# A change to a kernel

A Trainium2 kernel in raw Bass. Each change is traced through the code before it is run; then its result is given, and at the end why.

## The inputs

From the reference program:

~~~python
D_MODEL = 1024
BATCH = 1
SEQ = 128
DEPTH = 1
DEC_BATCH = 1
DEC_SEQ = 512
PAST_LEN = 128
GRID_W = 64
N_HEADS = 8
KV_HEADS = 2
HEAD_DIM = 128
Q_GROUP = N_HEADS // KV_HEADS
ATTN_WIDTH = N_HEADS * HEAD_DIM
KV_WIDTH = KV_HEADS * HEAD_DIM
WINDOW = 128
BLOCK = 128
ROPE_BASE = 10000.0
ROPE_AXIS_FREQS = HEAD_DIM // 4
LRU_WIDTH = 1024
LRU_BLOCKS = 8
LRU_BLOCK_W = LRU_WIDTH // LRU_BLOCKS
LRU_C = 8.0
CONV_W = 4
CONV_PAD_LEFT = 2
PEER_HEADS = 8
N_KEYS = 128
N_EXPERTS = N_KEYS * N_KEYS
PK_DIM = 256
PK_HALF = PK_DIM // 2
PEER_TOPK = 16
PEER_CHUNK = 128
NORM_EPS = 1e-6
NEG_INF = -1e30
IN_COLS = ATTN_WIDTH + 2 * KV_WIDTH + 2 * LRU_WIDTH + 2 * D_MODEL
IN_SPLITS = (ATTN_WIDTH,
             ATTN_WIDTH + KV_WIDTH,
             ATTN_WIDTH + 2 * KV_WIDTH,
             ATTN_WIDTH + 2 * KV_WIDTH + LRU_WIDTH,
             ATTN_WIDTH + 2 * KV_WIDTH + 2 * LRU_WIDTH,
             ATTN_WIDTH + 2 * KV_WIDTH + 2 * LRU_WIDTH + D_MODEL)
~~~

## The kernel

This version passes the check below. Parts that the changes do not touch are left out, as marked.

~~~python
from contextlib import ExitStack
import concourse.bass as bass
from concourse import mybir
ALU = mybir.AluOpType
ACT = mybir.ActivationFunctionType
AX_X = mybir.AxisListType.X
F32 = mybir.dt.float32
U32 = mybir.dt.uint32
P = 128
GELU_C = 0.044715
GELU_S = 0.7978845608028654
NEG_BIG = -3.0e38
class Chain:
    def __init__(self, eng, sem):
        self.eng, self.sem, self.n = eng, sem, 0
# ... lines 16 to 21 left out
    def link(self, ins):
        self.mark(ins)
        self.wait()
def hybrid_step(nc, ins, outs, ada_scratch):
    y_prompt, y_sample, new_k, new_v, new_hf, new_hb = outs
    D = ins["w_in"].shape[1]
    KD = D // P
    HD = ins["cache_k"].shape[-1]
    NKV = ins["cache_k"].shape[-2]
    NH = ins["attn_sink"].shape[-1]
    G = NH // NKV
    KVW = NKV * HD
    LB = ins["lru_w_a"].shape[2]
    HP = ins["peer_keys"].shape[1] * 2
    PH = HP // 2
    NKEY = ins["peer_keys"].shape[3]
    TOPK = 16
    SLOTS = PH * TOPK
# ... lines 40 to 48 left out
    TOK = [ins["x_prompt"].shape[1], ins["x_sample"].shape[1]]
    NT = [n // P for n in TOK]
    CH0 = [0, NT[0]]
    NCH = sum(NT)
# ... lines 53 to 198 left out
    def tile_source(key):
# ... lines 200 to 203 left out
        else:
            ph, what, i = (*key, 0)[:3]
            w_in = ins["w_in"][0]
            w, c = {
                "xr": (w_in, C_XR + i * P), "xg": (w_in, C_XG + i * P),
                "gr": (w_in, C_GR + i * P), "ga": (w_in, C_GA + i * P),
                "k": (w_in, C_K), "v": (w_in, C_V), "q": (w_in, C_Q + i * P),
                "ro": (ins["w_rnn_o"][0], i * P), "ao": (ins["w_attn_o"][0], i * P),
# ... lines 212 to 229 stand in the diff
    for k in range(half):
        steps[2] += [("u", C4, half + k), ("v", C3, 2 * k), ("v", C3, 2 * k + 1)]
    turns = [turn for step in steps for turn in step]
    step_start = [sum(len(step) for step in steps[:i]) for i in range(len(steps))]
    U3, U4, V4 = step_start[1:]
    C3_ROUTED = U3 + SLOTS - 2 * TOPK
# ... lines 236 to 242 stand in the diff
        r = min(open_slots(n), key=lambda q: -1 if holder[q] is None else holder[q])
        slot_of.append(r)
        held_before.append(holder[r])
        holder[r] = n
        fills[r] += 1
        landings.append(16 * fills[r])
    sum_rows = {c: [n for n, (table, c_, k) in enumerate(turns) if table == "v" and c_ == c] for c in (0, C3, C4)}
    finals = [0, C3, C4, *DENSE]
    gelus = [0, C3, C4]
# ... lines 252 to 254 left out
    with ExitStack() as ctx:
        def sb(name, shape, dt=F32):
            return ctx.enter_context(nc.sbuf_tensor(name, shape, dt))
        def sem(name):
            return ctx.enter_context(nc.semaphore(name))
        N1 = TOK[1]
        TILE = KD * TC
        o_h, o_w = 0, 2 * KD * N1
        o_keys = o_w + WR * TILE
        o_mix = o_keys + HP * NKEY
        big = sb("big", [P, o_mix + KD * N1])
# ... lines 266 to 268 left out
        featT = big[:, o_h + KD * N1:o_h + 2 * KD * N1].rearrange("p (k n) -> p k n", k=KD)
        mix_region = big[:, o_mix:o_mix + KD * N1]
# ... lines 271 to 276 left out
        work = sb("work", [P, 12 * N1])
        def wk(i, n=1):
            return work[:, i * N1:(i + n) * N1]
# ... lines 280 to 301 left out
        h2_all = sb("h2_all", [P, NCH, D])
        ada_late = {2: h2_all[0:2, C1 + 1:C1 + 3, :], 5: h2_all[0:2, C1:C1 + 1, :]}
        attn = sb("attn", [P, NKV * (N1 + P) + (NT[1] + 1) * KVW + 2 * N1 + 7 * P])
# ... lines 305 to 311 left out
        ktok = sb("ktok", [P, KVW])
        keysT = big[:, o_keys:o_keys + HP * NKEY].rearrange("p (i n) -> p i n", i=HP)
        ident = sb("ident", [P, P])
        vrows = sb("vrows", [P, P])
        vcols = sb("vcols", [P, P])
# ... lines 317 to 332 left out
        eidx = sb("eidx", [P, NCH, SLOTS], U32)
        gw = sb("gw", [P, NCH, SLOTS])
# ... lines 335 to 338 left out
        sel = sb("sel", [P, 4, SLOTS])
# ... lines 340 to 343 left out
        ring0_more = sb("ring0_more", [P, 2, D])
# ... lines 345 to 349 left out
        cut0 = vrows[:, :]
        assert HP == TOPK and 4 * TOPK * TOPK == D
        ring0 = [h2_all[:, c, :] for c in range(C1 + 1, NCH)] + [ring0_more[:, i, :] for i in range(2)]
        assert len(ring0) == RING0
# ... lines 354 to 379 stand in the diff
        def ps(key):
# ... lines 381 to 386 stand in the diff
        tile_full = [sem(f"tile_full{s}") for s in range(WR)]
        act_chain, dve_chain = sem("act_chain"), sem("dve_chain")
        act_stage, dve_stage, pe_stage = sem("act_stage"), sem("dve_stage"), sem("pe_stage")
        consts_in, vrows_in, kctx_in, bada_in, x_in, rows_in, final_in, lru_in = map(
            sem, ("consts_in", "vrows_in", "kctx_in", "bada_in", "x_in", "rows_in", "final_in", "lru_in"))
        ada_saved, mod_in = sem("ada_saved"), sem("mod_in")
        ident_in, rope_in, latents_in = map(sem, ("ident_in", "rope_in", "latents_in"))
        vcols_ready, silu_half, silu_ready, ada_ready = map(
            sem, ("vcols_ready", "silu_half", "silu_ready", "ada_ready"))
        lam_abs, lam_exp = sem("lam_abs"), sem("lam_exp")
        var_ready, std_ready, xn_ready = map(sem, ("var_ready", "std_ready", "xn_ready"))
        lat_var_ready, lat_std_ready, lat_xn_ready = map(sem, ("lat_var_ready", "lat_std_ready", "lat_xn_ready"))
        xc_ready, sq_ready, cub_ready, gtanh_ready = map(sem, ("xc_ready", "sq_ready", "cub_ready", "gtanh_ready"))
        e2_ready, w_ready, root_ready = map(sem, ("e2_ready", "w_ready", "root_ready"))
# ... lines 401 to 410 left out
        row_in = [sem(f"row_in{r}") for r in range(RING)]
        row0_in = [sem(f"row0_in{r}") for r in range(RING0)]
        slot0_used, sums0_done = sem("slot0_used"), sem("sums0_done")
        row_used = sem("row_used")
# ... lines 415 to 421 stand in the diff
        uT_full, uT_ready, a_full, g_ready, m_ready, v_used = map(
            sem, ("uT_full", "uT_ready", "a_full", "g_ready", "m_ready", "v_used"))
        dots_ready, gt_ready = map(sem, ("dots_ready", "gt_ready"))
        fvar_ready, fstd_ready, y_ready = sem("fvar_ready"), sem("fstd_ready"), sem("y_ready")
# ... lines 426 to 442 left out
        def _(sp_):
# ... lines 444 to 454 left out
            ):
                sp_.dma_start(vrows[r0:r0 + src.shape[0], :], src).then_inc(vrows_in, 16)
            sp_.dma_start(ident[:, :], ins["ident"]).then_inc(ident_in, 16)
            sp_.dma_start(b_ada, ins["b_ada"][0:1, :].partition_broadcast(2).rearrange("p o n -> p (o n)")).then_inc(bada_in, 16)
            def load_tile(key):
# ... lines 460 to 463 left out
                dst = keys_tile if key == ("keys",) else w_tile[slot[key]]
                sp_.dma_start(dst, tile_source(key)).then_inc(tile_full[slot[key]], 16)
# ... lines 466 to 469 left out
            sp_.dma_start(ktok[:, :], ins["cache_k"][0, 0].rearrange("s h d -> s (h d)")).then_inc(kctx_in, 16)
# ... lines 471 to 494 left out
            for ph in PHASES:
                lo = tiles.index((0, "xr", 0)) + 1 if ph == 0 else tiles.index((1, "xr", 0))
                hi = tiles.index((1, "xr", 0)) if ph == 0 else len(tiles)
                for key in tiles[lo:hi]:
# ... lines 499 to 507 left out
                    if key == (1, "xr", 4):
                        sp_.wait_ge(ada_ready, NADA)
                        sp_.dma_start(ada_scratch[:, 5 * D:6 * D], h2_all[0:2, C1, :]).then_inc(ada_saved, 16)
# ... lines 511 to 516 left out
                    if key == (ph, "out", 0):
                        sp_.wait_ge(attn_ready, NKV * sum(NT[:ph + 1]))
# ... lines 519 to 524 left out
                    if key == (0, "ga", 0):
                        sp_.wait_ge(v_ready, 2)
                        sp_.dma_start(new_k[0, 0].rearrange("s h d -> s (h d)"), ktok[:, :]).then_inc(saved, 16)
# ... lines 528 to 532 left out
            def store(i):
                c = finals[i]
                dst = y_prompt[0, c * P:(c + 1) * P, :] if c < NT[0] else y_sample[0, (c - NT[0]) * P:(c - NT[0] + 1) * P, :]
                sp_.wait_ge(y_ready, i + 1)
                sp_.dma_start(dst, x_all[:, c, :]).then_inc(saved, 16)
            def load_u(n):
                if n >= U_BUFS:
                    sp_.wait_ge(uT_full, 2 * (n - U_BUFS + 1))
                sp_.dma_start(u_tile[n % U_BUFS], ins["peer_u"][0, n * P:(n + 1) * P, :]).then_inc(u_in[n % U_BUFS], 16)
            def load_v(n):
                if n >= V_BUFS:
                    sp_.wait_ge(v_used, n - V_BUFS + 1)
                sp_.dma_start(v_tile[n % V_BUFS], ins["peer_v"][0, n * P:(n + 1) * P, :]).then_inc(v_in[n % V_BUFS], 16)
# ... lines 546 to 569 stand in the diff
                    sp_.dma_start(final_row[:, :], ins["final_g"].partition_broadcast(P)).then_inc(final_in, 16)
                if n == NKEY - 20:
                    store(0)
            for i in range(1, NCH):
                store(i)
            sp_.wait_ge(saved, 16 * (4 + NCH))
        @block.tensor
        def _(pe):
# ... lines 578 to 589 left out
            def stage_left():
                stage[0] += 1
                pe.drain().then_inc(pe_stage, 1)
# ... lines 593 to 601 left out
            close_unit(("vcols",), nc.tensor.transpose(u[:, 0:P], vrows[:, :], ident[:, :]))
# ... lines 603 to 824 left out
            def turn_u(n):
                pe.wait_ge(u_in[n % U_BUFS], 16 * (n // U_BUFS + 1))
                last_moved = n - 1 if n < AHEAD_U else n
                if last_moved > 0:
                    pe.wait_ge(uT_ready, 2 * last_moved)
                for k in range(KD):
                    last = nc.tensor.transpose(uT_ps(n)[k // 4][:, (k % 4) * P:(k % 4 + 1) * P],
                                               u_tile[n % U_BUFS][:, k * P:(k + 1) * P], ident[:, :])
                    if k % 4 == 3:
                        last.then_inc(uT_full, 1)
            def products(n):
                pe.wait_ge(uT_ready, 2 * n + 2)
# ... lines 837 to 843 stand in the diff
                pe.wait_ge(v_in[n % V_BUFS], 16 * (n // V_BUFS + 1))
                for i, c in enumerate(DENSE):
                    for h in range(2):
# ... lines 847 to 863 stand in the diff
        def _(dve):
            V = nc.vector
            chain = Chain(dve, dve_chain)
            link, mark = chain.link, chain.mark
# ... lines 868 to 871 left out
            def free(key):
                dve.drain().then_inc(bank_free[bank[key]], 1)
            def end_stage():
                stage[0] += 1
                dve.drain().then_inc(dve_stage, 1)
# ... lines 877 to 893 left out
            dve.drain().then_inc(lam_abs, 1)
# ... lines 895 to 898 left out
            V.tensor_tensor(siluT[:, :], silu_t[:, :], vcols[:, 0:2 * KD], ALU.mult).then_inc(silu_ready, 1)
# ... lines 900 to 914 left out
            def add_bias(n):
# ... lines 916 to 919 left out
                else:
                    at, c = (C1, n - 5 * per_c) if n in ada_topk else (C1 + 1 + (n // per_c - 2), n % per_c)
# ... lines 922 to 933 left out
            link(V.tensor_scalar(mod_a[:, :, :], cols[:, :, 1, :], 1.0, None, ALU.add))
            free(("mod",))
            for ci in range(2):
                link(V.tensor_tensor(mod_a[:, ci, :], mod_a[:, ci, :], vcols[:, V_G:V_G + KD], ALU.mult))
# ... lines 938 to 950 stand in the diff
            def route0(h):
                experts(0, h, h + 1)
                ids(0, h, h + 1)
            def serve(n):
                for _ in range(n):
                    if served[0] is None or served[0] == LEFT0 + SLOTS + FRONT:
                        return
                    if served[0] == LEFT0 + SLOTS and not gelu0[0]:
                        return
                    s_ = served[0] - LEFT0
# ... lines 961 to 965 left out
                    dve.wait_ge(row0_in[r], 16 * (s_ // RING0 + 1))
                    if s_ < SLOTS:
                        V.tensor_tensor_reduce(ring0[r], ring0[r], h2_all[:, 0, :], 1.0, 0.0, ALU.mult, ALU.add,
                                               dots[:, s_:s_ + 1]).then_inc(slot0_used, 1)
# ... lines 970 to 973 left out
                    else:
                        dve.wait_ge(slot0_used, RING0 + s_ - 1)
# ... lines 976 to 978 left out
            def rows(n):
                for turn in range(next_turn[0], next_turn[0] + n):
                    table, c, k = turns[turn]
                    r = slot_of[turn]
                    if table == "u":
                        dve.wait_ge(row_in[r], landings[turn])
                        V.tensor_tensor_reduce(ring[r], ring[r], h2_all[:, c, :], 1.0, 0.0, ALU.mult, ALU.add,
                                               dots[:, k:k + 1]).then_inc(row_used, 1)
                    else:
                        i = sum_rows[c].index(turn)
                        a_ = row_sums[c][i % 2]
                        if i >= 2:
                            dve.wait_ge(row_used, sum_rows[c][i - 2] + 1)
                        dve.wait_ge(row_in[r], landings[turn])
                        if c and i < 2:
                            V.tensor_scalar(a_, ring[r], gw[:, c, k:k + 1], None, ALU.mult).then_inc(row_used, 1)
                        else:
                            V.scalar_tensor_tensor(a_, ring[r], gw[:, c, k:k + 1], a_, ALU.mult, ALU.add).then_inc(row_used, 1)
                next_turn[0] += n
            def gelu_dots(c):
                if c == 0:
                    serve(LEFT0 + SLOTS)
                    dve.wait_ge(slot0_used, RING0 + SLOTS)
# ... lines 1002 to 1005 left out
                dve.drain().then_inc(dots_ready, 1)
                dve.wait_ge(gt_ready, gelus.index(c) + 1)
# ... lines 1008 to 1054 left out
            def places_of_64(c, h0):
                S = slice(h0 * TOPK, (h0 + 2) * TOPK)
# ... lines 1057 to 1064 left out
                first = sel[:, 3, S]
# ... lines 1066 to 1072 left out
            def best_diffs(c):
# ... lines 1074 to 1078 left out
                dve.drain().then_inc(bestdiff, 1)
            def pair_diffs(c, pair):
                h, S = 2 * pair, slice(2 * pair * TOPK, 2 * (pair + 1) * TOPK)
# ... lines 1082 to 1086 left out
                dve.drain().then_inc(bestdiff, 1)
            def pair_weights(c, pair):
                dve.wait_ge(soft_ready, softs.index((c, pair)) + 1)
                h, S = slice(2 * pair, 2 * pair + 2), slice(2 * pair * TOPK, 2 * (pair + 1) * TOPK)
                e = best[:, 1, S].rearrange("p (h k) -> p h k", h=2)
                link(V.tensor_reduce(sred[:, 0, h], e, AX_X, ALU.add))
                link(V.reciprocal(sred[:, 1, h], sred[:, 0, h]))
                link(V.tensor_tensor(gw[:, c, S].rearrange("p (h k) -> p h k", h=2), e,
# ... lines 1095 to 1112 stand in the diff
                link(V.tensor_scalar(pos[:, 2, S], pos[:, 0, S], TOPK - 1, None, ALU.bitwise_and))
                link(V.tensor_copy(sel[:, 0:2, S], pos[:, 1:3, S]))
                link(V.tensor_copy(it_f[:, 2 * h0:2 * h1, :], top_i[:, c - C1, 2 * h0:2 * h1, :] if c else top0_i[:, 2 * h0:2 * h1, :]))
            def expert_side(h0, h1, s, hot=hot):
                nh = h1 - h0
                S = slice(h0 * TOPK, h1 * TOPK)
# ... lines 1119 to 1121 left out
                at = sel[:, s, S].rearrange("p (h k) -> p h k", h=nh)
# ... lines 1123 to 1130 left out
            def ids(c, h0, h1):
                S = slice(h0 * TOPK, h1 * TOPK)
                link(V.scalar_tensor_tensor(sel[:, 0, S], sel[:, 2, S], float(NKEY), sel[:, 3, S], ALU.mult, ALU.add))
                link(V.tensor_copy(eidx[:, c, S], sel[:, 0, S]))
                dve.drain().then_inc(head_ready, h1 - h0)
            def routed(c):
                dve.wait_ge(soft_ready, softs.index(c) + 1)
# ... lines 1138 to 1142 left out
                dve.drain().then_inc(route_ready, 1)
# ... lines 1144 to 1163 left out
            def route(c, pair, between):
                for i in range(4):
                    hp = 4 * pair + i
                    topk(c - C1, hp, late34[:, c - C1 - 2, hp, :])
                    between(i)
                settle(c, pair, between)
            def pair_ids(c, pair):
                h = 2 * pair
# ... lines 1172 to 1178 stand in the diff
                topk(1, hp, late2[:, hp, :])
            dve.wait_ge(x_in, 16)
            dve.wait_ge(consts_in, 32)
            for ph in PHASES:
# ... lines 1183 to 1185 left out
                def norm_latents(t):
# ... lines 1187 to 1189 left out
                    if t == 0:
                        dve.wait_ge(zero_in, 16 * ZEROS)
                    variance(v, x, xn1[t])
                    dve.drain().then_inc(lat_var_ready, 1)
# ... lines 1194 to 1196 left out
                if ph == 0:
                    for t in range(NT[0]):
                        v, x = var1(0, t), x_all[:, t, :]
                        variance(v, x, xn[t % 2])
                        dve.drain().then_inc(var_ready, 1)
# ... lines 1202 to 1212 left out
                def conv(j):
# ... lines 1214 to 1225 left out
                    dve.drain().then_inc(xc_ready, 1)
# ... lines 1227 to 1354 left out
                for t in range(NT[ph]):
# ... lines 1356 to 1364 left out
                    if ph and t == 1:
                        serve(FRONT)
                        dve.wait_ge(slot0_used, RING0 + SLOTS + FRONT)
                    v = var2(ph, t)
                    variance(v, x_all[:, c, :], h2_all[:, c, :])
                    dve.drain().then_inc(var_ready, 1)
# ... lines 1371 to 1373 left out
                    V.tensor_tensor(h2_all[:, c, :], h2_all[:, c, :], shift_row, ALU.add).then_inc(xn_ready, 1)
# ... lines 1375 to 1377 left out
                for hp in range(HP):
# ... lines 1379 to 1397 left out
                    dve.drain().then_inc(topk_done, 1)
# ... lines 1399 to 1407 left out
                if ph == 0:
# ... lines 1409 to 1411 left out
                    dve.drain().then_inc(state_turned, 1)
                    dve.drain().then_inc(slot0_used, RING0)
                    served[0] = 0
                else:
                    search_second(HP - 1)
            def add_dense(c):
                link(V.tensor_tensor(sums_sb[c], sums_sb[c], gf_row[:, 1, :], ALU.mult))
# ... lines 1419 to 1436 stand in the diff
                    weigh(made[0])
                    made[0] += 1
            def rows_beside(n):
                for _ in range(n):
                    rows(1)
                    spent(ROW_US)
            def beside(n_rows):
                def between(i):
# ... lines 1445 to 1450 stand in the diff
                before[0] += 5.0
                pair_diffs(C1 + 1, pair)
# ... lines 1453 to 1463 stand in the diff
            add_sums(0, acc0)
            dve.drain().then_inc(sums0_done, 1)
            route(C3, 3, beside(SPREAD))
            routed(C3)
            for pair in range(PAIRS):
                if pair == PAIRS - 1:
                    dve.wait_ge(final_in, 48)
                    final(0, wk(4, 2))
# ... lines 1472 to 1482 left out
            dve.wait_ge(row_used, len(turns))
# ... lines 1484 to 1493 left out
        def _(act):
# ... lines 1495 to 1499 left out
            def end_stage():
                stage[0] += 1
                act.drain().then_inc(act_stage, 1)
                act.wait_ge(pe_stage, stage[0])
                act.wait_ge(dve_stage, stage[0])
            def run(out, in_, func, **kw):
                return nc.scalar.activation(out, in_, func, **kw)
            u = full(("vcols",))
            chain.link(run(vcols[:, :], u[:, 0:P], ACT.Identity))
            act.drain().then_inc(vcols_ready, 1)
            run(silu_t[:, :], vcols[:, 0:2 * KD], ACT.Tanh, scale=0.5).then_inc(silu_half, 1)
            act.wait_ge(lam_abs, 1)
            run(sp[:, 1, :], sp[:, 0, :], ACT.Exp, scale=-1.0).then_inc(lam_exp, 1)
            act.drain().then_inc(bank_free[bank[("vcols",)]], 1)
# ... lines 1514 to 1516 left out
            act.drain().then_inc(bank_free[bank[("kctx",)]], 1)
            end_stage()
            def soft(c):
                act.wait_ge(bestdiff, softs.index(c) + 1)
                S = slice(0, SLOTS) if c in gelus else slice(c[1] * 2 * TOPK, (c[1] + 1) * 2 * TOPK)
                run(best[:, 1, S], best[:, 1, S], ACT.Exp).then_inc(soft_ready, 1)
# ... lines 1523 to 1528 left out
            for ph in PHASES:
# ... lines 1530 to 1635 left out
                for i, q in enumerate(qs):
# ... lines 1637 to 1639 left out
                    for h in range(G):
                        u = full((ph, "pt", q, h))
                        values_done(act, Q, h)
                        run(pT[h % 2][:, 0:W], u[:, 0:W], ACT.Identity).then_inc(pT_ready[h % 2], 1)
                        act.wait_ge(pT_ready[h % 2], G // 2 * Q + h // 2 + 1)
                        act.drain().then_inc(bank_free[bank[(ph, "pt", q, h)]], 1)
                    if i + 1 < len(qs):
                        exps(i + 1)
                    for j in ([i - 1] if i else []) + ([i] if i == len(qs) - 1 else []):
                        q = qs[j]
                        u = full((ph, "ot", q))
                        run(featT[:, q[1] * G:(q[1] + 1) * G, q[0] * P:(q[0] + 1) * P],
                            u[:, :].rearrange("p (h s) -> p h s", h=G), ACT.Identity).then_inc(attn_ready, 1)
                        act.drain().then_inc(bank_free[bank[(ph, "ot", q)]], 1)
# ... lines 1654 to 1657 left out
                for t in range(NT[ph] + 1):
                    if t < NT[ph]:
                        v = var2(ph, t)
                        act.wait_ge(var_ready, nth(v))
                        run(nrm[:, v, 2:3], nrm[:, v, 1:2], ACT.Sqrt).then_inc(std_ready, 1)
                    if ph == 0 and t == 0:
                        modulate(1, 0)
                    for i in range(2 if t else 0):
                        u = full((ph, "h2", t - 1, i))
                        run(featT[:, 4 * i:4 * i + 4, (t - 1) * P:t * P], u[:, :].rearrange("p (k s) -> p k s", k=4),
                            ACT.Identity).then_inc(bank_free[bank[(ph, "h2", t - 1, i)]], 1)
                end_stage()
                def spread(hp):
                    u = full((ph, "sc", hp))
                    if ph == 0:
                        run(scores0[:, hp, :], u[:, 0:P], ACT.Identity).then_inc(bank_free[bank[(ph, "sc", hp)]], 1)
# ... lines 1674 to 1676 left out
                    run(scores_now[hp % 2], u[:, 0:P], ACT.Identity).then_inc(score_ready, 1)
# ... lines 1678 to 1680 left out
                for hp in range(HP):
# ... lines 1682 to 1686 left out
                    act.drain().then_inc(bank_free[bank[(ph, "pq", hp)]], 1)
                    act.drain().then_inc(pq_ready, 1)
                    if hp:
                        spread(hp - 1)
                    if ph and hp > 4 and hp % 4 == 2:
                        soft((C1, hp // 4 - 1))
                spread(HP - 1)
                if ph:
                    stage[0] += 1
                    act.drain().then_inc(act_stage, 1)
                    act.wait_ge(pe_stage, stage[0])
# ... lines 1698 to 1710 stand in the diff
                        soft(c)
                    elif what == "gelu":
# ... lines 1713 to 1724 stand in the diff
                    gelu(n - 1)
                answer(n)
            gelu(NKEY - 1)
            answer(NKEY)
            act.wait_ge(sums_full, 1)
            for c in DENSE:
                for h in range(2):
                    last = run(sums_sb[c][:, h * 512:(h + 1) * 512], psum[2 * (c % 2) + h][:, :], ACT.Identity)
# ... lines 1733 to 1736 left out
        def _(pool):
            g = nc.gpsimd
            def fetch(table, c, k, dst, landed):
                g.indirect_dma_start(dst, None, ins["peer_" + table][0],
                                     bass.IndirectOffsetOnAxis(ap=eidx[:, c, k:k + 1], axis=0)).then_inc(landed, 16)
# ... lines 1742 to 1752 left out
            pool.wait_ge(slot0_used, RING0 + SLOTS + FRONT)
            def rows(lo, hi):
                for turn in range(lo, hi):
                    table, c, k = turns[turn]
                    r, before = slot_of[turn], held_before[turn]
                    if table == "u" and k % TOPK == 0:
                        pool.wait_ge(head_ready, PH * gelus.index(c) + k // TOPK + 1)
                    if turn == C3_ROUTED:
                        pool.wait_ge(head_ready, PH * 2)
                    if turn == C4_ROUTED:
                        pool.wait_ge(head_ready, PH * 3)
# ... lines 1764 to 1785 stand in the diff
        'peer_v']
_OUTS = [((1, 128, 1024), 'float32'), ((1, 512, 1024), 'float32'), ((1, 1, 128, 2, 128), 'float32'),
         ((1, 1, 128, 2, 128), 'float32'), ((1, 1, 1024), 'float32'), ((1, 1, 1024), 'float32')]
def _constants(np, tokens, head_dim, block, grid_w, topk):
    freqs = head_dim // 4
    rows = tokens // grid_w
    row = np.repeat(np.arange(rows, dtype=np.float32), grid_w)
    col = np.tile(np.arange(grid_w, dtype=np.float32), rows)
# ... lines 1794 to 1797 left out
    before = np.where(k >= q, 0.0, -1e30).astype(np.float32)
    after = np.where(k <= q, 0.0, -1e30).astype(np.float32)
# ... lines 1800 to 1806 left out
def kernel(**inputs):
# ... lines 1808 to 1815 left out
    for name, a in given.items():
        arrays[f"in_{name}_dram"] = a
        ins[name] = nc.dram_tensor(f"in_{name}_dram", a.shape, _mybir.dt.from_np(a.dtype), kind="ExternalInput").ap()
# ... lines 1819 to 1825 left out
~~~

## The check

Each version is built for the chip and then run in the instruction-level simulator with its race detector on. The run must end, and the outputs must be finite and agree with the reference within bounds. A version can fail by a data race, a semaphore race, a deadlock, NaN or inf, wrong values, a read of memory that it has not written, or a refusal by the build. The simulator fills memory that was never written with NaN and refuses most reads of bytes that still belong to an earlier tile.

## Change 1, to the kernel above

~~~diff
--- before.py
+++ after.py
@@ -212,18 +212,26 @@
                 "out": (ins["w_out"][0], i * TC), "pq": (ins["peer_w_q"][0], i * P),
             }[what]
         return w.rearrange("(k p) n -> p k n", p=P)[:, :, c:c + TC]
-    RING = 10
+    RING = 9
     C1 = CH0[1]
     DENSE = (C1, C1 + 1)
     C3, C4 = C1 + 2, C1 + 3
     TOKENS = len(DENSE) * P
     PAIRS, PARTS = PH // 2, 7
     BESIDE_ROWS, FIRST_BESIDE = 4, 12
-    AHEAD_U, KEPT, U_BUFS, V_BUFS, W_BUFS, M_BUFS = 44, 48, 2, 4, 3, 2
+    AHEAD_U, LAG, KEPT, U_BUFS, V_BUFS, W_BUFS, M_BUFS = 34, 4, 8, 2, 4, 3, 2
     EXPERTS = NKEY * NKEY
-    ZEROS = EXPERTS * TOKENS // (P * D)
+    ZEROS = EXPERTS * P // (P * D)
+    BUILD = 4
+    HOTS = 2 * BUILD
+    BUILDS = SLOTS // BUILD
+    STAGE = 16
+    QI = NKEY // 4
+    IDS_AT, BUILDS_FROM, BUILDS_EACH = 20, 22, 3
+    builds_after = {n: range(min(BUILDS_EACH * (n - BUILDS_FROM), BUILDS), min(BUILDS_EACH * (n - BUILDS_FROM + 1), BUILDS))
+                    for n in range(BUILDS_FROM, AHEAD_U)}
+    assert builds_after[AHEAD_U - 1].stop == BUILDS
     FRONT, BESIDE = 48, 32
-    BESIDE_HEAD = 3
     half = SLOTS // 2
     steps = [[("v", 0, k) for k in range(FRONT, SLOTS)], [("u", C3, k) for k in range(SLOTS)],
              [("u", C4, k) for k in range(half)], [("v", C4, k) for k in range(SLOTS)]]
@@ -236,7 +244,7 @@
     C4_ROUTED = U4 + half + 3 * (half - 2 * TOPK)
     assert turns[C3_ROUTED] == ("u", C3, SLOTS - 2 * TOPK) and turns[C4_ROUTED] == ("u", C4, SLOTS - 2 * TOPK)
     def open_slots(turn):
-        return [0, 1, 2, 3, 4] + [5, 6] * (turn >= BESIDE) + [7, 8] * (turn >= C3_ROUTED) + [9] * (turn >= C4_ROUTED)
+        return [0, 1, 2, 3, 4, 5] + [6, 7] * (turn >= C3_ROUTED) + [8] * (turn >= C4_ROUTED)
     slot_of, held_before, fills, landings = [], [], [0] * RING, []
     holder = [None] * RING
     for n in range(len(turns)):
@@ -354,26 +362,33 @@
         acc0 = [gf_row[:, 1, :], final_row[:, :]]
         late2 = mix_region[:, 0:2 * D].rearrange("p (h n) -> p h n", h=HP)
         late34 = big[:, o_h:o_h + KD * N1].rearrange("p (t h n) -> p t h n", t=2, h=HP)
-        ring = [attn[:, i * D:(i + 1) * D] for i in range(4)] + [ring0_more[:, 0, :]]
-        ring += [mix_region[:, i * D:(i + 1) * D] for i in range(2)]
+        ring = [attn[:, i * D:(i + 1) * D] for i in range(4)] + [ring0_more[:, i, :] for i in range(2)]
         ring += [big[:, o_h + i * D:o_h + (i + 1) * D] for i in range(2)] + [wk(4, 2)]
         assert len(ring) == RING
         sums_sb = {c: big[:, o_w + i * D:o_w + (i + 1) * D] for i, c in enumerate(DENSE)}
-        w_flat = nc.dram_tensor("w_flat", (EXPERTS * TOKENS, 1), F32, kind="Internal").ap()
+        w_flat = nc.dram_tensor("w_flat", (EXPERTS * P, 1), F32, kind="Internal").ap()
         w_zero = w_flat.rearrange("(z p x) o -> z p (x o)", p=P, x=D)
-        w_block = w_flat.rearrange("(a p x) o -> a p (x o)", p=P, x=TOKENS)
+        w_block = w_flat.rearrange("(a p x) o -> a p (x o)", p=P, x=P)
+        g_later = nc.dram_tensor("g_later", (AHEAD_U, P, TOKENS), F32, kind="Internal").ap()
+        w_later = nc.dram_tensor("w_later", (P, QI * P), F32, kind="Internal").ap()
         zero = h2_all[:, NCH - 1, :]
-        widx = eidx[:, C1:C1 + len(DENSE), :]
-        tok = sb("tok", [P, len(DENSE)])
+        widx = eidx[:, C1, :]
+        tok = sb("tok", [P, 1])
+        iota128 = vcols
         u_tile, v_tile = [wk(6, 2), wk(8, 2)], [wk(2, 2)] + [h2_all[:, i, :] for i in range(3)]
-        uT = [r.rearrange("p (k n) -> p k n", k=KD) for r in (wk(10, 2), ring0_more[:, 1, :])]
-        g_buf = [big[:, o_w + n * TOKENS:o_w + (n + 1) * TOKENS] for n in range(KEPT - KD)]
-        g_buf += [featT[:, k, TOKENS:2 * TOKENS] for k in range(KD)]
-        w_buf = [work[:, 0:TOKENS], work[:, TOKENS:2 * TOKENS], work[:, 3 * TOKENS:4 * TOKENS]]
+        uT = [r.rearrange("p (k n) -> p k n", k=KD) for r in (wk(10, 2), h2_all[:, 0, :])]
+        g_stage = [featT[:, k, TOKENS:2 * TOKENS] for k in range(KEPT)]
+        g_back = [wk(0)[:, 0:TOKENS], wk(0)[:, TOKENS:2 * TOKENS], wk(1)[:, TOKENS:2 * TOKENS]]
+        w_first = [wk(1)[:, P:2 * P], attn[:, 4 * D + TOKENS:4 * D + TOKENS + P], vrows[:, :]]
+        w_second = big[:, o_w:o_w + 3 * QI * P].rearrange("p (q t i) -> p q t i", q=3, i=QI)
+        out_stage = [r.rearrange("p (t i) -> p t i", i=QI) for r in (wk(0), h2_all[:, 1, 0:STAGE * QI])]
+        hots = [r.rearrange("p (s t n) -> p s t n", s=2, n=P) for r in (wk(2, 2), h2_all[:, C1 + 1, :])]
+        hot_a, hot_b = ([hots[t // BUILD][:, s_, t % BUILD, :] for t in range(HOTS)] for s_ in range(2))
+        ids_T = (ktok[:, :], vrows[:, :])
         m_buf = [ktok[:, :], attn[:, 4 * D:4 * D + TOKENS]]
         acc4 = [big[:, o_h + (2 + i) * D:o_h + (3 + i) * D] for i in range(2)]
         cut_late = wk(1)[:, 0:P]
-        assert (KEPT - KD) * TOKENS == 10 * D and 2 * TOKENS == N1
+        assert KEPT == KD and 3 * QI * P == 12 * D and STAGE * QI == N1 and 2 * TOKENS == N1
         low = [ctx.enter_context(nc.psum_tensor(f"bank{b}", [P, 512], F32)) for b in range(4)]
         x_psum = [ctx.enter_context(nc.psum_tensor(f"pair{i}", [P, D], F32)) for i in range(2)]
         psum = low + [x_psum[i][:, j * 512:(j + 1) * 512] for i in range(2) for j in range(2)]
@@ -381,6 +396,8 @@
             return psum[bank[key]]
         def uT_ps(n):
             return psum[0:2] if n < AHEAD_U and n % 2 else psum[4:6]
+        def uT_of(n):
+            return uT[n % 2 if n < AHEAD_U else 0]
         a_ps = [psum[6][:, 0:TOKENS], psum[7][:, 0:TOKENS]]
         bank_full = [sem(f"bank_full{b}") for b in range(8)]
         bank_free = [sem(f"bank_free{b}") for b in range(8)]
@@ -415,7 +432,12 @@
         head_ready, score_ready, topk_done = map(sem, ("head_ready", "score_ready", "topk_done"))
         sums_full, sums_free = sem("sums_full"), sem("sums_free")
         zero_ready, zero_in, pair_ready = map(sem, ("zero_ready", "zero_in", "pair_ready"))
-        scattered = [sem(f"scattered{i}") for i in range(len(DENSE))]
+        scattered = sem("scattered")
+        ids_split, ids_turned, ids_ready, hot_ready, w_full, w_moved, w_back = map(
+            sem, ("ids_split", "ids_turned", "ids_ready", "hot_ready", "w_full", "w_moved", "w_back"))
+        w_saved = [sem(f"w_saved{r}") for r in range(2)]
+        g_saved = [sem(f"g_saved{r}") for r in range(KEPT)]
+        g_in = [sem(f"g_in{r}") for r in range(W_BUFS)]
         u_in = [sem(f"u_in{r}") for r in range(U_BUFS)]
         v_in = [sem(f"v_in{r}") for r in range(V_BUFS)]
         w_in = [sem(f"w_in{r}") for r in range(W_BUFS)]
@@ -546,24 +568,48 @@
             def load_w(n):
                 if n >= W_BUFS:
                     sp_.wait_ge(m_ready, n - W_BUFS + 1)
-                sp_.dma_start(w_buf[n % W_BUFS], w_block[n]).then_inc(w_in[n % W_BUFS], 16)
-            for n in range(AHEAD_U + U_BUFS):
+                sp_.dma_start(w_first[n % W_BUFS], w_block[n]).then_inc(w_in[n % W_BUFS], 16)
+                if n < AHEAD_U:
+                    sp_.wait_ge(g_saved[n % KEPT], 16 * (n // KEPT + 1))
+                    sp_.dma_start(g_back[n % W_BUFS], g_later[n]).then_inc(g_in[n % W_BUFS], 16)
+            def save_g(n):
+                sp_.wait_ge(g_ready, n + 1)
+                sp_.dma_start(g_later[n], g_stage[n % KEPT]).then_inc(g_saved[n % KEPT], 16)
+            def save_later(g):
+                sp_.wait_ge(w_moved, (g + 1) * STAGE // BUILD)
+                sp_.dma_start(w_later[:, g * STAGE * QI:(g + 1) * STAGE * QI], out_stage[g % 2].rearrange("p t i -> p (t i)"))                    .then_inc(w_saved[g % 2], 16)
+            groups, g = SLOTS // STAGE, 0
+            for n in range(U_BUFS):
                 load_u(n)
-                if n == AHEAD_U // 2:
-                    sp_.wait_ge(pair_ready, PAIRS + 1)
-                    for i in range(V_BUFS):
-                        load_v(i)
-            for i in range(len(DENSE)):
-                sp_.wait_ge(scattered[i], 16 * SLOTS)
+            for n in range(AHEAD_U):
+                load_u(n + U_BUFS)
+                if n:
+                    save_g(n - 1)
+                while n in builds_after and (g + 1) * STAGE // BUILD <= builds_after[n].start:
+                    save_later(g)
+                    g += 1
+            save_g(AHEAD_U - 1)
+            while g < groups:
+                save_later(g)
+                g += 1
+            sp_.wait_ge(a_full, AHEAD_U)
+            for w in w_saved:
+                sp_.wait_ge(w, 16 * groups // 2)
+            for n in range(V_BUFS):
+                load_v(n)
+            sp_.wait_ge(scattered, 16 * SLOTS)
             for n in range(W_BUFS):
                 load_w(n)
             for n in range(NKEY):
-                if AHEAD_U + n + U_BUFS < NKEY:
-                    load_u(AHEAD_U + n + U_BUFS)
+                if AHEAD_U <= n + LAG and n + LAG + U_BUFS < NKEY:
+                    load_u(n + LAG + U_BUFS)
                 if n + W_BUFS < NKEY:
                     load_w(n + W_BUFS)
                 if n + V_BUFS < NKEY:
                     load_v(n + V_BUFS)
+                if n == QI + 8:
+                    sp_.wait_ge(m_ready, QI)
+                    sp_.dma_start(w_second[:, 0, :, :].rearrange("p t i -> p (t i)"), w_later).then_inc(w_back, 16)
                 if n == 8:
                     sp_.wait_ge(sums0_done, 1)
                     sp_.dma_start(gf_row[:, 1, :], ada_scratch[1, 5 * D:6 * D].partition_broadcast(P)).then_inc(final_in, 16)
@@ -837,7 +883,7 @@
                 if n >= 2:
                     pe.wait_ge(g_ready, n - 1)
                 for k in range(KD):
-                    last = nc.tensor.matmul(a_ps[n % 2], uT[n % 2][:, k, :], featT[:, k, 0:TOKENS], start=(k == 0), stop=(k == KD - 1))
+                    last = nc.tensor.matmul(a_ps[n % 2], uT_of(n)[:, k, :], featT[:, k, 0:TOKENS], start=(k == 0), stop=(k == KD - 1))
                 last.then_inc(a_full, 1)
             def sums(n):
                 pe.wait_ge(m_ready, n + 1)
@@ -847,17 +893,34 @@
                         last = nc.tensor.matmul(psum[2 * (c % 2) + h][:, :], m_buf[n % M_BUFS][:, i * P:(i + 1) * P],
                                                 v_tile[n % V_BUFS][:, h * 512:(h + 1) * 512], start=(n == 0), stop=(n == NKEY - 1))
                 last.then_inc(v_used, 1)
+            def turn_ids():
+                pe.wait_ge(ids_split, 1)
+                for n, src in enumerate((sel[:, 2, :], sel[:, 3, :], gw[:, C1 + 1, :])):
+                    last = nc.tensor.transpose(psum[2][:, n * P:(n + 1) * P], src, ident[:, :])
+                last.then_inc(ids_turned, 1)
+            def weights(m):
+                pe.wait_ge(hot_ready, m + 1)
+                if m >= 2:
+                    pe.wait_ge(w_moved, m - 1)
+                for t in range(BUILD):
+                    at = (m * BUILD + t) % HOTS
+                    last = nc.tensor.matmul(psum[2 + m % 2][:, t * P:(t + 1) * P], hot_b[at], hot_a[at], start=True, stop=True)
+                last.then_inc(w_full, 1)
             turn_u(0)
             for n in range(AHEAD_U):
                 if n + 1 < AHEAD_U:
                     turn_u(n + 1)
                 products(n)
+                if n == IDS_AT:
+                    turn_ids()
+                for m in builds_after.get(n, ()):
+                    weights(m)
             for n in range(NKEY):
-                if AHEAD_U + n < NKEY:
-                    turn_u(AHEAD_U + n)
+                if AHEAD_U <= n + LAG < NKEY:
+                    turn_u(n + LAG)
                 sums(n)
-                if AHEAD_U + n < NKEY:
-                    products(AHEAD_U + n)
+                if AHEAD_U <= n + LAG < NKEY:
+                    products(n + LAG)
             pe.drain().then_inc(sums_full, 1)
         asks = {}
         @block.vector
@@ -938,13 +1001,15 @@
             end_stage()
             served = [None]
             gelu0 = [False]
-            BACKLOG_US, AHEAD_US, ALONE_US = 30.0, 4.8, 130.0
+            BACKLOG_US, ALONE_US = 30.0, 100.0
+            def block_at(us):
+                return int(us / 4.8 if us < 4.8 * BUILDS_FROM else BUILDS_FROM + (us - 4.8 * BUILDS_FROM) / 7.8)
             clock, made, before = [0.0], [0], [BACKLOG_US]
             def ask(what, c):
                 if made[0]:
-                    at = AHEAD_U + made[0]
+                    at = max(AHEAD_U - 1, made[0] + LAG)
                 else:
-                    at = min(int((before[0] + clock[0]) / AHEAD_US) + 1, AHEAD_U)
+                    at = min(block_at(before[0] + clock[0]) + 1, AHEAD_U - 1)
                 asks.setdefault(min(at, NKEY), []).append((what, c))
             HEADS_IN_LOOP = 3
             LEFT0 = PH - HEADS_IN_LOOP
@@ -1095,18 +1160,18 @@
                                      sred[:, 1, h].unsqueeze(2).to_broadcast([P, 2, TOPK]), ALU.mult))
                 dve.drain().then_inc(pair_ready, 1)
             def pair_places(c, pair):
-                i, S = DENSE.index(c), slice(2 * pair * TOPK, 2 * (pair + 1) * TOPK)
+                S = slice(2 * pair * TOPK, 2 * (pair + 1) * TOPK)
+                assert c == C1
                 link(V.scalar_tensor_tensor(sel[:, 0, S], sel[:, 2, S], float(NKEY), sel[:, 3, S], ALU.mult, ALU.add))
-                link(V.tensor_scalar(sel[:, 1, S], sel[:, 0, S], float(TOKENS), tok[:, i:i + 1], ALU.mult, ALU.add))
-                link(V.tensor_copy(widx[:, i, S], sel[:, 1, S]))
+                link(V.tensor_scalar(sel[:, 1, S], sel[:, 0, S], float(P), tok[:, 0:1], ALU.mult, ALU.add))
+                link(V.tensor_copy(widx[:, S], sel[:, 1, S]))
             def number_tokens():
-                link(V.scalar_tensor_tensor(sel[:, 0, :].rearrange("p (a b) -> p a b", b=TOPK),
+                link(V.scalar_tensor_tensor(iota128[:, :].rearrange("p (a b) -> p a b", b=TOPK),
                                             iota16[:, 0:P // TOPK].unsqueeze(2).to_broadcast([P, P // TOPK, TOPK]),
                                             float(TOPK), iota16[:, :].unsqueeze(1).to_broadcast([P, P // TOPK, TOPK]),
                                             ALU.mult, ALU.add))
-                link(V.tensor_tensor(sel[:, 1, :], ident[:, :], sel[:, 0, :], ALU.mult))
+                link(V.tensor_tensor(sel[:, 1, :], ident[:, :], iota128[:, :], ALU.mult))
                 link(V.tensor_reduce(tok[:, 0:1], sel[:, 1, :], AX_X, ALU.add))
-                link(V.tensor_scalar(tok[:, 1:2], tok[:, 0:1], float(P), None, ALU.add))
             def expert_places(c, h0, h1):
                 S = slice(h0 * TOPK, h1 * TOPK)
                 link(V.tensor_scalar(pos[:, 1, S], pos[:, 0, S], 4, None, ALU.logical_shift_right))
@@ -1172,7 +1237,8 @@
                 places_of_64(c, h)
                 for s in range(2):
                     expert_side(h, h + 2, s)
-                pair_places(c, pair)
+                if c == C1:
+                    pair_places(c, pair)
             def search_second(hp):
                 u = (1, "sc", hp)
                 dve.wait_ge(bank_free[bank[u]], use[u])
@@ -1419,18 +1485,40 @@
                 link(V.tensor_tensor(x_all[:, c, :], x_all[:, c, :], sums_sb[c], ALU.add))
             def share(total, i, n):
                 return total * (i + 1) // n - total * i // n
-            PART_US, ROW_US = (1.8, 1.8, 1.8, 1.8, 4.3, 5.3, 2.8), 1.3
+            PART_US, ROW_US, HOT_US = (1.8, 1.8, 1.8, 1.8, 4.3, 5.3, 2.8), 1.3, 1.45
             BOTH_US, SUM_US = 8.2, 3.5
             def sums_at(n):
-                both = NKEY - AHEAD_U
-                return BOTH_US * min(n, both) + SUM_US * max(n - both, 0)
-            WORK = 2 * PAIRS * sum(PART_US) + ROW_US * (len(turns) - BESIDE) + 30.0
+                first, both = AHEAD_U - LAG, NKEY - AHEAD_U
+                return SUM_US * min(n, first) + BOTH_US * min(max(n - first, 0), both) + SUM_US * max(n - first - both, 0)
+            WORK = 2 * PAIRS * sum(PART_US) + ROW_US * (len(turns) - BESIDE) + HOT_US * BUILDS + 30.0
             def weigh(n):
+                if n == 0:
+                    dve.wait_ge(w_moved, BUILDS)
+                if n == 3 * QI:
+                    dve.wait_ge(w_back, 16)
                 if n >= M_BUFS:
                     dve.wait_ge(v_used, n - M_BUFS + 1)
-                dve.wait_ge(g_ready, n + 1)
+                if n < AHEAD_U:
+                    dve.wait_ge(g_in[n % W_BUFS], 16 * (n // W_BUFS + 1))
+                else:
+                    dve.wait_ge(g_ready, n + 1)
                 dve.wait_ge(w_in[n % W_BUFS], 16 * (n // W_BUFS + 1))
-                V.tensor_tensor(m_buf[n % M_BUFS], g_buf[n % KEPT], w_buf[n % W_BUFS], ALU.mult).then_inc(m_ready, 1)
+                m, g_ = m_buf[n % M_BUFS], g_back[n % W_BUFS] if n < AHEAD_U else g_stage[n % KEPT]
+                V.tensor_tensor(m[:, 0:P], g_[:, 0:P], w_first[n % W_BUFS], ALU.mult)
+                V.tensor_tensor(m[:, P:2 * P], g_[:, P:2 * P], w_second[:, n // QI % 3, :, n % QI], ALU.mult).then_inc(m_ready, 1)
+            def one_hots(m):
+                t0 = m * BUILD
+                both, weight = ids_T
+                if m == 0:
+                    dve.wait_ge(ids_ready, 1)
+                if m >= 2:
+                    dve.wait_ge(w_full, m - 1)
+                V.tensor_tensor(hots[m % 2][:, 1, :, :], both[:, P + t0:P + t0 + BUILD].unsqueeze(2).to_broadcast([P, BUILD, P]),
+                                iota128[:, :].unsqueeze(1).to_broadcast([P, BUILD, P]), ALU.is_equal)
+                for t in range(BUILD):
+                    last = V.tensor_scalar(hots[m % 2][:, 0, t, :], iota128[:, :], both[:, t0 + t:t0 + t + 1],
+                                           weight[:, t0 + t:t0 + t + 1], ALU.is_equal, ALU.mult)
+                last.then_inc(hot_ready, 1)
             def spent(us):
                 clock[0] += us
                 while made[0] < NKEY and clock[0] >= ALONE_US + (WORK - ALONE_US) * sums_at(made[0]) / sums_at(NKEY):
@@ -1445,6 +1533,16 @@
                     spent(PART_US[i])
                     rows_beside(share(n_rows, i, PARTS))
                 return between
+            next_hot = [0]
+            def hots_beside(pair):
+                def between(i):
+                    spent(PART_US[i])
+                    end = BUILDS * max(PARTS * pair + i - 1, 0) // (2 * PARTS - 2)
+                    for m in range(next_hot[0], end):
+                        one_hots(m)
+                        spent(HOT_US)
+                    next_hot[0] = end
+                return between
             pair_ids(C1, PAIRS - 1)
             for pair in range(PAIRS):
                 best_of_64(C1 + 1, 2 * pair)
@@ -1453,11 +1551,13 @@
                 pair_ids(C1 + 1, pair)
                 before[0] += 7.0
                 pair_weights(*((C1 + 1, pair - 1) if pair else (C1, PAIRS - 1)))
-            route(C3, 0, beside(0))
             pair_weights(C1 + 1, PAIRS - 1)
+            dve.drain().then_inc(ids_split, 1)
+            route(C3, 0, hots_beside(0))
+            route(C3, 1, hots_beside(1))
+            assert next_hot[0] == BUILDS
             SPREAD = SLOTS // PAIRS
-            route(C3, 1, beside((U3 - BESIDE) // 3))
-            route(C3, 2, beside(U3 - BESIDE - (U3 - BESIDE) // 3))
+            route(C3, 2, beside(U3 - BESIDE))
             rows_beside(U3 - next_turn[0])
             dve.wait_ge(row_used, U3)
             dve.wait_ge(final_in, 16)
@@ -1698,13 +1798,16 @@
             def move_u(n):
                 for i in range(2):
                     act.wait_ge(uT_full, 2 * n + i + 1)
-                    run(uT[n % 2][:, 4 * i:4 * i + 4, :], uT_ps(n)[i][:, :].rearrange("p (k n) -> p k n", k=4), ACT.Identity)\
+                    run(uT_of(n)[:, 4 * i:4 * i + 4, :], uT_ps(n)[i][:, :].rearrange("p (k n) -> p k n", k=4), ACT.Identity)\
                         .then_inc(uT_ready, 1)
             def gelu(n):
                 act.wait_ge(a_full, n + 1)
-                if n >= KEPT:
-                    act.wait_ge(m_ready, n - KEPT + 1)
-                run(g_buf[n % KEPT], a_ps[n % 2], ACT.Gelu_apprx_tanh).then_inc(g_ready, 1)
+                old = n - KEPT
+                if 0 <= old < AHEAD_U:
+                    act.wait_ge(g_saved[old % KEPT], 16 * (old // KEPT + 1))
+                elif old >= 0:
+                    act.wait_ge(m_ready, old + 1)
+                run(g_stage[n % KEPT], a_ps[n % 2], ACT.Gelu_apprx_tanh).then_inc(g_ready, 1)
             def answer(n):
                 for what, c in asks.get(n, ()):
                     if what == "soft":
@@ -1713,12 +1816,30 @@
                         gelu_dots(c)
                     else:
                         final(c)
+            def spread_ids():
+                act.wait_ge(ids_turned, 1)
+                both, weight = ids_T
+                for n, dst in enumerate((both[:, 0:P], both[:, P:], weight)):
+                    last = run(dst, psum[2][:, n * P:(n + 1) * P], ACT.Identity)
+                last.then_inc(ids_ready, 1)
+            def move_weights(m):
+                g, t0 = m // (STAGE // BUILD), m * BUILD
+                act.wait_ge(w_full, m + 1)
+                if g >= 2 and t0 % STAGE == 0:
+                    act.wait_ge(w_saved[g % 2], 16 * (g // 2))
+                built = psum[2 + m % 2][:, :].rearrange("p (t q i) -> p q t i", t=BUILD, i=QI)
+                run(w_second[:, :, t0:t0 + BUILD, :], built[:, 0:3, :, :], ACT.Identity)
+                run(out_stage[g % 2][:, t0 % STAGE:t0 % STAGE + BUILD, :], built[:, 3, :, :], ACT.Identity).then_inc(w_moved, 1)
             move_u(0)
             for n in range(AHEAD_U):
                 if n + 1 < AHEAD_U:
                     move_u(n + 1)
                 gelu(n)
                 answer(n)
+                if n == IDS_AT:
+                    spread_ids()
+                for m in builds_after.get(n, ()):
+                    move_weights(m)
             for n in range(AHEAD_U, NKEY):
                 move_u(n)
                 if n > AHEAD_U:
@@ -1764,22 +1885,19 @@
                     if before is not None:
                         pool.wait_ge(row_used, before + 1)
                     fetch(table, c, k, ring[r], row_in[r])
-            def scatter(i, h):
+            def scatter(h):
                 if h % 2 == 0:
-                    pool.wait_ge(pair_ready, PAIRS * i + h // 2 + 1)
+                    pool.wait_ge(pair_ready, h // 2 + 1)
                 if h:
-                    pool.wait_ge(scattered[i], 16 * TOPK * h)
+                    pool.wait_ge(scattered, 16 * TOPK * h)
                 for k in range(h * TOPK, (h + 1) * TOPK):
-                    g.indirect_dma_start(w_flat, bass.IndirectOffsetOnAxis(ap=widx[:, i, k:k + 1], axis=0),
-                                         gw[:, DENSE[i], k:k + 1], None, compute_op=ALU.add).then_inc(scattered[i], 16)
+                    g.indirect_dma_start(w_flat, bass.IndirectOffsetOnAxis(ap=widx[:, k:k + 1], axis=0),
+                                         gw[:, C1, k:k + 1], None, compute_op=ALU.add).then_inc(scattered, 16)
             rows(0, BESIDE)
             pool.wait_ge(zero_in, 16 * ZEROS)
             for h in range(PH):
-                scatter(0, h)
-            for h in range(PH):
-                scatter(1, h)
-                rows(BESIDE + BESIDE_HEAD * h, BESIDE + BESIDE_HEAD * (h + 1))
-            rows(BESIDE + BESIDE_HEAD * PH, len(turns))
+                scatter(h)
+            rows(BESIDE, len(turns))
 _INS = ['x_prompt', 'x_sample', 'c', 'cache_k', 'cache_v', 'state_h_fwd', 'state_h_bwd', 'c_ctx', 'norm_attn_g',
         'norm_ffn_g', 'final_g', 'w_ada', 'b_ada', 'w_in', 'attn_sink', 'conv_w', 'conv_b', 'lru_w_a', 'lru_b_a',
         'lru_w_i', 'lru_b_i', 'lru_lambda', 'w_attn_o', 'w_rnn_o', 'w_out', 'peer_w_q', 'peer_keys', 'peer_u',
~~~

### Trace

1. Hunks in order.
- Constants: RING 10→9; AHEAD_U 44→34, LAG 4, KEPT 48→8; ZEROS halved; BUILD 4, BUILDS 32, STAGE 16, QI 32; `builds_after` covers n=22..33.
- `open_slots`: slots 0-5 always, 6-7 from C3_ROUTED, 8 from C4_ROUTED.
- Buffers: `ring`, `w_flat`, `g_later`, `w_later`, `uT`, `g_stage`, `g_back`, `w_first`, `w_second`, `out_stage`, `hots`, `ids_T`, `iota128 = vcols`.
- Semaphores: `scattered` becomes one; `ids_*`, `hot_ready`, `w_*`, `g_saved`, `g_in` are new.
- SP: `load_w`, `save_g`, `save_later`, new loops, `w_back`.
- PE: `turn_ids`, `weights`, LAG.
- DVE: `ask`, `pair_places`, `number_tokens`, `weigh`, `one_hots`, `hots_beside`, route order.
- ACT: `gelu`, `spread_ids`, `move_weights`. Pool: one-chunk scatter.

2. Build schedule. For n=22, `range(0,3)`; n=27 gives 15..17; n=32 gives 30,31; n=33 gives min(33,32)..32, empty with stop 32. The assertion holds, and 32 builds of 4 tokens cover 128 tokens.

3. PE against ACT in the ahead loop. PE at n runs `turn_u(n+1)`, `products(n)`, then builds. ACT at n runs `move_u(n+1)`, `gelu(n)`, `answer(n)`, then `move_weights`. Build m≥2 on PE waits `w_moved ≥ m-1`. At n=22, m=0,1 are free and m=2 needs w_moved 1, which ACT gives after gelu(22), fed by products(22). It moves.

4. PSUM banks. `uT_ps` takes psum[0:2] for odd n<34 and psum[4:6] otherwise; builds take 2 and 3; `a_ps` takes 6 and 7. `turn_ids` writes bank 2 columns 0..383 and ACT reads them in `spread_ids`. `weights(0)` rewrites bank 2 with no wait on ids_ready in its own body. It does wait `hot_ready ≥ 1`, and `one_hots(0)` waits `ids_ready ≥ 1`, raised by the last of three ordered ACT reads. Increments arrive on completion, so bank 2 is free by then. Bank 3's first use is in the build, after earlier stages.
The dense sums use banks 0..3 (DENSE = 1,2: c%2 gives banks 2,3 then 0,1). `sums(0)` waits `m_ready ≥ 1`, and `weigh(0)` waits `w_moved ≥ 32`, so banks 2,3 are moved. Banks 0,1 last hold uT 33, and `products(33)` waited uT_ready. `start=True` in each of four 128-column groups clears bank bits, but each is a single matmul, so nothing accumulates wrongly.

5. uT in the late phase. `uT_of(n)` is uT[0] for n≥34. Does uT[0] get rewritten by move_u(34) while products(32) reads it? move_u(34) waits uT_full 2*34+1, from turn_u(34), which PE issues after products(33); matmuls complete in order. move_u(35) waits turn_u(35), behind products(34). PE `turn_u(35)`: last_moved = 35, needing uT_ready 70 = moves 0..34 done. Good. turn_u(34) needs uT_ready 68, moves 0..33. Good.
uT[1] is h2_all[:,0,:], also v_tile[1]. SP waits `a_full ≥ 34` before load_v; products(33) is the last reader. h2_all chunk 0 was read by dots of chunk 0, in `serve`, finished before `slot0_used` reached its end before phase 1's t=1. Good.

6. LAG loop on PE: n=30 is the first with n+4=34. n=0..29 run only sums. Loading: `load_u` in the ahead loop reaches n=35; late loads begin at n+4≥34, load_u(36) at n=30, up to 127. Continuous: 36..127. load_u(36) waits uT_full 2*35=70, from turn_u(35), issued at PE n=31, after sums(30). SP at n=30 is blocked before load_w(33), load_v(34). sums(30) needs m_ready 31, w 30, v 30, loaded at SP n=27 and n=26. Good. sums(31) needs w 31 (n=28) and v 31 (n=27). PE at n=31: turn_u(35) precedes sums(31). No cycle.

7. ACT: gelu(34) in the late loop. The loop is move_u(34), then at 35 `move_u(35)`, `gelu(34)`, `answer(35)`. move_u(35) needs turn_u(35), which PE issues after products(34), so a_full 35 is given. products(36) waits g_ready ≥ 35: gelu(34), follows move_u(35). Fine.
gelu(34): old=26, waits g_saved[2] ≥ 16*4: saves of blocks 2,10,18,26 give four. Good. gelu(42): old=34 waits m_ready 35. DVE weigh(34) waits g_ready 35. PE n=38 has products(42). sums(34) came earlier. Good. gelu(8): old=0, g_saved[0] ≥16, by save_g(0).

8. SP ahead loop: iteration n runs load_u(n+2), waiting uT_full 2*(n+1): turn_u(n). Then save_g(n-1) waits g_ready n. gelu(8) needs save_g(0), at SP n=1. Fine.
`save_later(g)` in iteration n fires if (g+1)*4 ≤ builds_after[n].start: n=24, start 6, g=0; n=25, start 9, g=1. ACT `move_weights` for g=2, m=8 at n=24, waits w_saved[0] ≥ 16. SP at n=24: load_u(26) waits turn_u(25), issued by PE at the head of n=24; save_g(23); then save_later(0) waits w_moved ≥4, done at n=23. PE reaches turn_u(25) after builds 3..5 at n=23; ACT has those without save. Good. m=12 is in n=26 (12..14), g=3 needs group 1, w_moved 8; SP n=25 has start 9. m=16 (n=27) needs group 2, w_moved 12: SP n=26, start 12. m=20 (n=28, 18..20): group 3 needs 16, SP n=28 start 18, whose head load_u(30) waits turn_u(29), at the head of PE n=28. turn_u(29) needs uT_ready 2*28, moved at ACT n=27. Fine. m=24 (n=30): group 4, w_moved 20, SP n=29 start 21. m=28 (n=31, 27..29): group 5, w_moved 24, SP n=30, start 24. Good.

9. `w_saved` final wait: 8 groups, `16*8//2`=64 each. Matches four per parity.

10. g_back/w_first for n<34. load_w(n) for n≥3 waits m_ready n-2; g_in[n%3] sequence n//3+1 matches. g_back[0], [1] = wk(0), also out_stage[0]; the w_saved waits precede load_w. g_back[2] = wk(1) columns 256..511; w_first[0] = wk(1) 128..255; cut_late = wk(1) 0..127. Disjoint. w_first[1] = attn 4D+256..383, m_buf[1] = attn 4D..4D+255: disjoint. w_first[2] = vrows = ids_T weight: last read is one_hots(31), and `w_full`/`w_moved` 32 precedes w_saved. m_buf[0] = ktok = ids_T both; weigh is DVE itself, after w_moved 32. v_tile[0] = wk(2,2) = hots[0], v_tile[2] = h2_all 1 holds out_stage[1]: all loaded after w_saved. hots[1] = h2_all C1+1 = chunk 2, v_tile[3]=chunk 2? The list is h2_all[:, i] for i in range(3), so v_tile[1..3] = chunks 0,1,2. Chunk 2 is hots[1], read by builds through 31, finished. load_v waits w_saved only, enough.
But cut0 is vrows, and cut_late's users are unseen. ids_T weight in vrows is live while `route(C3, 0/1)` runs; cut_late is the separate name for that.

11. w_second at big o_w, 3*32*128=12288=12D words. sums_sb also sits at o_w, written after sums_full. Earlier g_buf occupied 10D there. WR*TILE is unseen; the region was the weight ring, all tiles of which are consumed before this stage, but whether 12D fits within WR*TILE is not printed. The keys follow at o_keys, also dead by then.
Weigh indexing: `w_second[:, n//32%3, :, n%32]`. Block q holds experts with first key 32q+i; n in 96..127 maps to q=0, reloaded after m_ready ≥ 32 at SP n=40, `w_back` 16 waited by weigh(96). Shape [P,128] strided by 32. The layout: w_later [P, 32*128] with columns t*32+i; reload `p t i -> p (t i)` matches.

12. one-hot orientation. matmul out = hot_b.T @ hot_a: `hot_b` is hots[.,1] compared with both[:,P+t], second key; hot_a first key compared with both[:,t], weighted. K is the slot partition. Output [n2, n1] per token: partitions are the second key, columns the first key. psum column t*128 + q*32+i: `p (t q i)` matches. ids: sel 2 and sel 3 transposed to [slot, token]; expert id = sel2*128+sel3. Block n has partition p = expert n*128+p. g is [expert, token]. Consistent. Duplicate slots add in the matmul.

13. When do sel 2,3 and gw chunk C1+1 survive? turn_ids reads them after ids_split, which follows pair_weights. Then DVE runs `route(C3, 0, hots_beside(0))`. Does anything rewrite sel[:, 2:4] before PE's turn_ids at n=20 reads them? `hots_beside(0)(0)` has end = 32*max(-1,0)//12 = 0; i=1: 0; i=2: 32*1//12 = 2, so one_hots(0), waiting ids_ready ≥ 1, falls at between(2). `route` calls topk then between for i=0..3, all before `settle`. settle does best_of/places_of_64, which writes sel[:,3] (`first = sel[:, 3, S]`). So the DVE waits for ids_ready after topk i=2, before any sel write. ids_ready follows the reads. Closed.

14. iota128 = vcols, written by number_tokens on DVE. vcols carries norm gains (V_G), silu inputs and others. Where is number_tokens called? The call is in left-out lines, unchanged; it formerly wrote sel and needs sel free. `vcols` readers after the call would see iota. The modulation for `mod_a` reads vcols before phase 0; conv weights in vcols are possibly later. The call could sit early in phase 1 or beside zeroing. sel would be clobbered by chunk-0 routing, so it can be anywhere between, since tok is separate. Not settled by printed lines; vcols reads by ACT after are not visible.

15. Pool scatter and `eidx`: widx = eidx[:, C1]. scatter h even waits pair_ready h//2+1; C1 pairs come first, and C1 pair 3 arrives from pair_weights at pair=0 of the C1+1 loop. Total 4 for C1. Formerly SP waited pair_ready PAIRS+1 for load_v; removed, replaced by a_full.
Indices: sel0*128+tok, max 128*128*128 = 2^21 <2^24, exact.
w_zero: ZEROS = 16384*128/(131072)=16, each [P,D]. DVE and Pool use ZEROS by name.

16. Rows. Slots 4,5 = ring0_more both; ring0_more[:,1] formerly uT[1]. Pool waits slot0_used to its end before `rows`, which covers ring0. Slots 6,7 are big o_h.. (late34), from C3_ROUTED; slot 8 = wk(4,2) from C4_ROUTED. Both regions and turns are the old 7,8,9. BESIDE=32 rows then the scatter: rows 0..31 with 6 slots need row_used of rows 0..25. DVE consumption of rows now starts only at `route(C3, 2, …)`, after one_hots 0..31. Formerly, too, 32 rows before scatter, at 7 slots from BESIDE with route(C3,0,beside(0)) first. Now Pool blocks at row 6 until DVE uses row 0, i.e. at route(C3,2). Scatter waits behind. Does DVE in route(C3, 0/1/2) weigh before the scatter ends? `spent` calls `weigh` when clock ≥ 100 us and made; weigh(0) needs w_in[0], from load_w(0), after scattered 16*128. Scatter needs rows(0,32), i.e. row_used up to 26 on DVE. If weigh(0) is emitted before rows 0..25 are served, it deadlocks.

17. Clock computation. `before` is separate from clock; does clock start at 0 in route(C3,0)? Route charges PART_US sums 19.3 each over 7 betweens: pairs 0 and 1 give 38.6, plus 32*1.45 = 46.4, total 85.0. Below 100. Then route(C3,2): n_rows U3-32. turns: FRONT=48, so step 0 has 80 v rows; U3 may be 80 plus whatever step insertion left it; `U3` = len(steps[0]) = 80. If weigh(0) came first there, a cycle would follow. But `WORK` charges only `len(turns) - BESIDE` rows and `beside(U3 - BESIDE)` asks for 48, so rows 0..31 are served earlier in left-out lines. Step 16 is corrected: the scatter does not hang on route(C3,2).

18. The SP side has another fixed point: `if n == 8: sp_.wait_ge(sums0_done, 1)`. By then SP has issued load_w up to 8+3=11. load_w(12) is issued at n=9, behind that wait. So any weigh(12) placed on the DVE before the `sums0_done` drain would wait on w_in[0] for block 12 while SP waits on the DVE. How many weighs precede the drain?
Turns are 80+128+(64+192)+128 = 592. WORK = 8*19.3 + 1.3*560 + 46.4 + 30 = 958.8. `sums_at(128)` = 3.5*30 + 8.2*94 + 3.5*4 = 889.8. weigh(12) is emitted once the clock reaches 100 + 858.8*42/889.8 = 140.5.
The clock after `route(C3, 2, beside(48))` is 85.0 + 19.3 + 62.4 = 166.7. At 166.7, sums_at(n) ≤ 69.1, so weighs 0..19 have been emitted. The drain `dve.drain().then_inc(sums0_done, 1)` follows `add_sums(0, acc0)`, later on the same queue.
In the earlier code the same point had 57.9+62.4 = 120.3 against ALONE_US 130.0: no weigh before it.

19. Check the escape: can load_w(12) come from elsewhere? Only `for n in range(W_BUFS)` (0..2) and `load_w(n + W_BUFS)`, all on SP in order. The weigh waits `g_in[0]` and `w_in[0]` ≥ 16*5, and four landings (0,3,6,9) give 64. The DVE stops; SP stops at n=8; PE stops at sums(12).

20. Weighing: race and orientation questions closed; vcols' later readers and `WR` are open on unseen lines. The circular wait of steps 18-19 is on every schedule, since both queues are fixed at build. The forecast is a hang, DVE at weigh(12) and SP at `sums0_done`.

Verdict before the run: it deadlocks (chance of passing: 6 in 100).

### Result

The version deadlocked.

~~~text
DeadlockException: Deadlock detected!
simulate(): machine quiescent with 9 timeline(s) still parked — deadlock:
  Core 0: DVE waits for SP, SP waits for DVE.
  Core 0: DVE is stuck at I-12173 (EventSemaphore, just before kernel.py:1507): g_in0 (Sem217) is 64 and must be >= 80. SP I-561 (DMACopy, kernel.py:574) would add 16, but comes 3 instructions after I-556, where SP is stuck; 7 more instructions would add to it.
  Core 0: SP is stuck at I-556 (DMACopy, kernel.py:615): sums0_done (Sem189) is 0 and must be >= 1. DVE I-12306 (Drain, just before kernel.py:1211) would add 1, but comes 81 instructions after I-12173, where DVE is stuck.
  Core 0: PL is stuck at I-18597 (RegisterMove, just before kernel.py:1861): row_used (Sem190) is 66 and must be >= 67. DVE I-12217 (TensorScalarPtr, kernel.py:1061) would add 1, but comes 25 instructions after I-12173, where DVE is stuck; 525 more instructions would add to it.
  Core 0: PE is stuck at I-5163 (EventSemaphore, just before kernel.py:893): m_ready (Sem233) is 12 and must be >= 13. DVE I-12175 (TensorTensor, kernel.py:1508) would add 1, but comes 2 instructions after I-12173, where DVE is stuck; 115 more instructions would add to it.
  Core 0: ACT is stuck at I-16503 (Activation, kernel.py:1606): uT_full (Sem229) is 68 and must be >= 69. PE I-5275 (Matmult, kernel.py:877)
~~~

## Trying a fix

Steps 18 and 19 found this. DVE waits for `g_in0` 80 with 64 present, before weigh(12); SP holds that load behind `sums0_done` 0 of 1. The fixed `n == 8` must come later: by step 18's count, at 16 or more, but before DVE needs `final_in` 48.

~~~diff
--- before.py
+++ after.py
@@ -611,5 +611,5 @@
                     sp_.wait_ge(m_ready, QI)
                     sp_.dma_start(w_second[:, 0, :, :].rearrange("p t i -> p (t i)"), w_later).then_inc(w_back, 16)
-                if n == 8:
+                if n == 24:
                     sp_.wait_ge(sums0_done, 1)
                     sp_.dma_start(gf_row[:, 1, :], ada_scratch[1, 5 * D:6 * D].partition_broadcast(P)).then_inc(final_in, 16)
~~~

Weighs 0 to 19 precede the drain; SP issues `load_w(19)` at n=16, so the wait at 24 no longer holds them. SP's n=24 needs 25 weighs, and about 33 are emitted by the end of `route(C3, 3, beside(SPREAD))`, before the `final_in` 48 wait. Step 14's `vcols` readers, the room for `w_second`, and races or late waits that the hang hid remain the risk, and they weigh less than the closed cycle. Chance of passing: 80 in 100.

The patched version passed the check.

The run confirms the race-clean order of this schedule in the simulator; the patched version was not run on a chip. The patch cures the fault and adds no wait: it moves the one on `sums0_done` behind the loads that the weighs before the drain need. It gives up only the earlier issue of the `gf_row` and `final_row` loads, which now wait for SP's n == 24. Raising `ALONE_US` would be another place to mend. The 24 is a constant that no assertion ties to the clock.

## Why change 1 failed

The rule is from the code: each queue runs in order, so neither DVE nor SP can pass its wait. Before the change the clock at `sums0_done` was about 121.2 (58.8 of parts and 62.4 of rows), under `ALONE_US` 130.0, so no weigh came before the drain. A chip would hang too, as both orders are fixed in the program (not run).

The trace in hindsight. Steps 18 and 19 decided it, with the right cause.
Step 17: "sums 19.3 each" is false: `PART_US` sums to 19.6. So its 38.6 is 39.2 and 85.0 is 85.6. In step 18, WORK is 961.2, not 958.8, and 140.5, 166.7 and 120.3 become about 140.65, 167.6 and 121.2; weighs 0 to 19 stands.
Step 6: load_u(36) waits for 70 "from turn_u(35)": turn_u(34) gives it, at n=30. Step 8: "load_u(26) waits turn_u(25)" should be turn_u(24), and load_u(30) waits turn_u(28). The uT_ready 2*28 that turn_u(29) needs is complete with move_u(27), at ACT n=26, not n=27.
Step 10: "load_v waits w_saved only" is false: SP also waits `a_full` 34 before it, as step 5 says.
Step 16: rows start "only at `route(C3,2)`", in substance, is false; step 17 corrects it by inference from left-out lines, and the message's `row_used` agrees: 32 rows before that route and 34 in it.
Steps 11 and 14 stayed open on unseen lines; the patched version keeps both and passes the check.

To carry over. When a change moves work earlier on one queue, by a build-time clock or otherwise, count how many of its items now precede the increment of each semaphore that the loading queue waits on mid-stream. Compare that count with the loads issued ahead of that wait.
